# A change to a kernel

A Trainium2 kernel in Tile. Each change is traced through the code before it is run; then its result is given, and at the end why.

## The inputs

From the reference program:

~~~python
D_MODEL = 1024
BATCH = 1
SEQ = 1024
DEPTH = 2
CHUNK = 64
Q_BLOCK = 128
N_A_LAYERS = DEPTH // 2
N_B_LAYERS = DEPTH - N_A_LAYERS
HEAD_DIM = 64
FOX_HEADS = D_MODEL // HEAD_DIM
DIFF_HEADS = D_MODEL // (2 * HEAD_DIM)
DIFF_V_DIM = 2 * HEAD_DIM
D_FF = 2816
CONV_WIDTH = 3
ROPE_THETA = 10000.0
LN_EPS = 1e-5
RMS_EPS = 1e-5
DN_ALPHA = (2 * DEPTH) ** 0.25
DN_BETA = (8 * DEPTH) ** -0.25
kernel_name = 'yoco_fox_diffattn_convffn_deepnorm'
_drawn_inputs = setup_inputs
def setup_inputs(seed: int = 0) -> dict:
    key = jax.random.key(seed)
    ks = jax.random.split(key, 20)
    d = D_MODEL
    f32 = jnp.float32
    nrm = lambda k, shape, sc: jax.random.normal(k, shape, f32) * sc
    return {
        'x': jax.random.normal(ks[0], (BATCH, SEQ, d), f32),
        'a_w_in': nrm(ks[1], (N_A_LAYERS, d, 3 * d + FOX_HEADS), d ** -0.5),
        'a_b_f': jax.random.uniform(ks[2], (N_A_LAYERS, FOX_HEADS), f32, 1.0, 6.0),
        'a_w_out': nrm(ks[3], (N_A_LAYERS, d, d), DN_BETA * d ** -0.5),
        'kv_w': nrm(ks[4], (d, 2 * DIFF_HEADS * HEAD_DIM + DIFF_HEADS * DIFF_V_DIM), d ** -0.5),
        'b_w_q': nrm(ks[5], (N_B_LAYERS, d, 2 * DIFF_HEADS * HEAD_DIM), d ** -0.5),
        'b_lambda': nrm(ks[6], (N_B_LAYERS, 4, HEAD_DIM), 0.1),
        'b_subln_g': 1.0 + nrm(ks[7], (N_B_LAYERS, DIFF_V_DIM), 0.02),
        'b_w_out': nrm(ks[8], (N_B_LAYERS, DIFF_HEADS * DIFF_V_DIM, d), DN_BETA * d ** -0.5),
        'ffn_w_in': nrm(ks[9], (DEPTH, d, 2 * D_FF), d ** -0.5),
        'ffn_conv_w': nrm(ks[10], (DEPTH, CONV_WIDTH, 2 * D_FF), CONV_WIDTH ** -0.5),
        'ffn_conv_b': nrm(ks[11], (DEPTH, 2 * D_FF), 0.02),
        'ffn_w_out': nrm(ks[12], (DEPTH, D_FF, d), DN_BETA * D_FF ** -0.5),
        'ln_attn_g': 1.0 + nrm(ks[13], (DEPTH, d), 0.02),
        'ln_attn_b': nrm(ks[14], (DEPTH, d), 0.02),
        'ln_ffn_g': 1.0 + nrm(ks[15], (DEPTH, d), 0.02),
        'ln_ffn_b': nrm(ks[16], (DEPTH, d), 0.02),
    }
def setup_inputs(seed=0):
    import zlib
    import numpy as np
    out = dict(_drawn_inputs(seed))
    spreads = {}
    factors = {'b_subln_g': 8.0, 'ffn_conv_b': 5.87}
    for name, (base, spread) in spreads.items():
        noise = np.random.default_rng([zlib.crc32(name.encode()), seed]).standard_normal(out[name].shape)
        drawn = base * np.exp(spread * noise) if base else spread * noise
        out[name] = __import__('jax').numpy.asarray(drawn.astype(out[name].dtype))
    for name, factor in factors.items():
        out[name] = (out[name] * factor).astype(out[name].dtype)
    return out
~~~

## The kernel

This version passes the check below.

~~~python
import math
from contextlib import ExitStack
import numpy as np
import concourse.bass as bass
from concourse import mybir
from concourse.masks import make_identity
from concourse._compat import with_exitstack
F32 = mybir.dt.float32
F32R = mybir.dt.float32r
AF = mybir.ActivationFunctionType
ALU = mybir.AluOpType
AX = mybir.AxisListType
PSUM = bass.MemoryType.PSUM
DRAM = bass.MemoryType.DRAM
P = 128
S = 1024
D = 1024
KT = D // P
NT = S // P
HD = 64
NHA = 16
NHB = 8
FF = 2816
NH = FF // P
EPS = 1e-5
ALPHA = 4 ** 0.25
LAMBDA_INIT = 0.8 - 0.6 * math.exp(-0.3 * 1)
BIG = 1e30
class Weave:
    def __init__(self):
        self.clock = 0.0
        self.at = {}
    def run(self, *streams):
        live = [dict(gen=g, total=t, ahead=a, done=0.0, cond=None) for g, t, a in streams]
        while live:
            best, when = None, None
            for st in live:
                r = st["cond"]() if st["cond"] else 0.0
                if r is None:
                    continue
                r = max(r, self.clock)
                key = (r, st["done"] / st["total"] - st["ahead"])
                if best is None or key < when:
                    best, when = st, key
            self.clock = when[0]
            best["cond"] = None
            c = next(best["gen"], None)
            if c is None:
                live.remove(best)
            elif callable(c):
                best["cond"] = c
            else:
                self.clock += c
                best["done"] += c
    def after(self, key, lat=0.0):
        return lambda: None if key not in self.at else self.at[key] + lat
def plain(gen):
    for _ in gen:
        pass
def take(gen, n):
    for _ in range(n):
        c = next(gen, None)
        if c is None:
            return
        yield c
@with_exitstack
def trunk_kernel(ctx, tc, A):
    nc = tc.nc
    f32 = lambda ap: ap.bitcast(F32)
    def move(out, in_):
        nc.sync.dma_start(out=f32(out) if out.dtype == F32R else out, in_=f32(in_) if in_.dtype == F32R else in_)
    def pools(*names, side=None):
        st = ExitStack()
        kw = {"side": side} if side else {}
        return st, [st.enter_context(tc.tile_pool(name=n, bufs=1, reuse_waits="tile", **kw)) for n in names]
    const = ctx.enter_context(tc.tile_pool(name="const", bufs=1))
    wpool = ctx.enter_context(tc.tile_pool(name="wpool", bufs=3))
    sm = ctx.enter_context(tc.tile_pool(name="sm", bufs=6))
    psum = ctx.enter_context(tc.tile_pool(name="psum", bufs=2, space=PSUM))
    dram = ctx.enter_context(tc.tile_pool(name="dram", bufs=1, space=DRAM))
    ident = const.tile([P, P], F32, name="ident")
    make_identity(nc, ident)
    ident_r = const.tile([P, P], F32R, name="ident_r")
    nc.vector.tensor_copy(ident_r, ident)
    mask_f = const.tile([P, P], F32, name="mask_f")
    mask_a = const.tile([P, P], F32R, name="mask_a")
    nc.gpsimd.memset(mask_f, 0.0)
    nc.gpsimd.affine_select(out=mask_f, in_=mask_f, pattern=[[-1, P]], compare_op=ALU.is_ge,
                            fill=BIG, base=0, channel_multiplier=1)
    nc.vector.tensor_copy(mask_a, mask_f)
    mask_b = const.tile([P, 64], F32R, name="mask_b")
    nc.gpsimd.memset(mask_f[:, 0:64], 0.0)
    nc.gpsimd.memset(mask_f[0:64, 0:64], BIG)
    nc.vector.tensor_copy(mask_b, mask_f[:, 0:64])
    mhalf = const.tile([P, 1], F32, name="mhalf")
    nc.gpsimd.memset(mhalf, -0.5)
    qk_scale = const.tile([P, 1], F32, name="qk_scale")
    nc.vector.memset(qk_scale[0:HD], -0.125)
    nc.vector.memset(qk_scale[HD:P], 1.0)
    xh = [None, None]
    xl = [None, None]
    def new_x(pool):
        for s in range(2):
            xh[s] = pool.tile([P, KT, 512], F32R, name=f"xh{s}", tag=f"xh{s}")
            xl[s] = pool.tile([P, KT, 512], F32R, name=f"xl{s}", tag=f"xl{s}")
    def xcols(parts, k, t0, n):
        s, o = divmod(t0, 512)
        return parts[s][:, k, o:o + n]
    def round_to(eng, out, in_):
        if eng == "act":
            nc.scalar.copy(out, in_)
        elif eng == "dve":
            nc.vector.tensor_copy(out, in_)
        else:
            nc.gpsimd.tensor_scalar(out, in_, 1.0, 0.0, ALU.mult, ALU.add)
    def sub(eng, out, a, b):
        e = nc.vector if eng == "dve" else nc.gpsimd
        e.tensor_tensor(out, a, b, ALU.subtract)
    def split_w(src, eng, n=1024, into=None):
        raw = wpool.tile([P, n], F32, name="raw", tag="raw", bufs=2)
        nc.sync.dma_start(out=raw, in_=src)
        if into is None:
            into = (wpool.tile([P, n], F32R, name="whi", tag="whi"), wpool.tile([P, n], F32R, name="wlo", tag="wlo"))
        round_to(eng[0], into[0], raw)
        sub(eng[1], into[1], raw, f32(into[0]))
        return into
    def mm3_steps(ps, pairs, every, cost):
        n = 3 * len(pairs)
        i = 0
        for lh, ll, rh, rl in pairs:
            for a, b in ((lh, rh), (lh, rl), (ll, rh)):
                nc.tensor.matmul(ps, a, b, start=(i == 0), stop=(i == n - 1))
                i += 1
                if i % every == 0:
                    yield every * cost
    def mm3(ps, pairs):
        plain(mm3_steps(ps, pairs, 3, 0.0))
    def x_half(w, s):
        return [(w[0][:, k * P:(k + 1) * P], w[1][:, k * P:(k + 1) * P], xh[s][:, k, :], xl[s][:, k, :])
                for k in range(KT)]
    def layer_norm(y, g_bc, b_bc):
        st = sm.tile([P, 2, 6], F32, name="st", tag="st", bufs=3)
        for h in range(2):
            nc.vector.bn_stats(st[:, h, :], y[:, h * 512:(h + 1) * 512])
        mv = sm.tile([P, 2], F32, name="mv", tag="mv", bufs=3)
        nc.vector.bn_aggr(mv, st.rearrange("p a b -> p (a b)"))
        rs = sm.tile([P, 1], F32, name="rs", tag="rs", bufs=3)
        nc.gpsimd.tensor_scalar(rs, mv[:, 1:2], 1.0, EPS, ALU.mult, ALU.add)
        nc.gpsimd.tensor_tensor(rs, rs, mhalf, ALU.pow)
        nm = sm.tile([P, 1], F32, name="nm", tag="nm", bufs=3)
        nc.gpsimd.tensor_scalar(nm, mv[:, 0:1], rs, -1.0, ALU.mult, ALU.mult)
        nc.scalar.activation(y, y, AF.Identity, bias=nm, scale=rs)
        nc.vector.tensor_tensor(y, y, g_bc, ALU.mult)
        nc.vector.tensor_tensor(y, y, b_bc, ALU.add)
    def x_from(y, t):
        s, o = divmod(t * P, 512)
        for g in range(2):
            ps = psum.tile([P, 4, P], F32, name="tps", tag="T")
            for k in range(4):
                nc.tensor.transpose(ps[:, k, :], y[:, (4 * g + k) * P:(4 * g + k + 1) * P], ident)
            hi = xh[s][:, 4 * g:4 * g + 4, o:o + P]
            lo = xl[s][:, 4 * g:4 * g + 4, o:o + P]
            nc.scalar.copy(hi, ps)
            nc.vector.tensor_tensor(lo, ps, f32(hi), ALU.subtract)
    def bc_row(dst, src):
        nc.sync.dma_start(out=dst, in_=src.partition_broadcast(P))
    class OutProj:
        def __init__(self, xp, w_src, oT_d, parts, res, x_d, y, g_bc, b_bc, ln):
            self.xp, self.w_src, self.oT_d, self.parts, self.res, self.x_d = xp, w_src, oT_d, parts, res, x_d
            self.y, self.g_bc, self.b_bc, self.ln = y, g_bc, b_bc, ln
        def start(self):
            self.ws = []
            for s in range(2):
                hi = self.xp.tile([P, 4, D], F32R, name=f"wo_hi{s}", tag=f"xh{s}")
                lo = self.xp.tile([P, 4, D], F32R, name=f"wo_lo{s}", tag=f"xl{s}")
                for k in range(4):
                    split_w(self.w_src[4 * s + k], ("gps", "dve"), into=(hi[:, k, :], lo[:, k, :]))
                    self.ws.append((hi[:, k, :], lo[:, k, :]))
            bc_row(self.g_bc, A["lnp"][self.ln])
            bc_row(self.b_bc, A["lnp"][self.ln + 1])
        def tile(self, t):
            oraw = wpool.tile([P, KT, P], F32, name="oraw", tag="raw", bufs=2)
            src = self.oT_d[:, :, t * P:(t + 1) * P].rearrange("k p s -> p k s")
            for k0, k1 in self.parts:
                nc.sync.dma_start(out=oraw[:, k0:k1, :], in_=src[:, k0:k1, :])
            oh = wpool.tile([P, KT, P], F32R, name="oh", tag="whi")
            ol = wpool.tile([P, KT, P], F32R, name="ol", tag="wlo")
            round_to("act", oh, oraw)
            sub("dve", ol, oraw, f32(oh))
            y = self.y[t % 2]
            nc.sync.dma_start(out=y, in_=self.res[t])
            for h in range(2):
                ps = psum.tile([P, 512], F32, name="op", tag="D")
                c = slice(h * 512, (h + 1) * 512)
                yield from mm3_steps(ps, [(oh[:, k, :], ol[:, k, :], self.ws[k][0][:, c], self.ws[k][1][:, c])
                                          for k in range(KT)], 6, 216)
                nc.vector.scalar_tensor_tensor(y[:, c], y[:, c], ALPHA, ps, ALU.mult, ALU.add)
            layer_norm(y, self.g_bc, self.b_bc)
            nc.sync.dma_start(out=self.x_d[t], in_=y)
        def stream(self, W, ready):
            yield W.after("dense")
            self.start()
            for t in range(NT - 2):
                yield ready(t)
                yield from self.tile(t)
    def ffn(layer, op, xp, y_lo, rest, tail):
        Y = {t: y_lo[0].tile([P, D], F32, name=f"y{t}") for t in range(y_lo[1])}
        new_x(xp)
        for t in range(y_lo[1]):
            nc.sync.dma_start(out=Y[t], in_=op.x_d[t])
        plain(op.tile(NT - 2))
        for t in range(4):
            x_from(Y[t], t)
        plain(op.tile(NT - 1))
        x_from(Y[4], 4)
        fp = yp = cw = cb = None
        def late_y():
            for t in range(5, NT):
                if t in Y:
                    x_from(Y[t], t)
                elif t >= NT - 2:
                    x_from(op.y[t % 2], t)
        def hidden(i):
            nonlocal fp, yp, cw, cb
            ws = [split_w(A["w1"][layer, i + half * NH], ("act", "dve")) for half in range(2)]
            us = [psum.tile([P, S], F32, name="u", tag="S") for half in range(2)]
            if i == 0:
                for s in range(2):
                    for half in range(2):
                        mm3(us[half][:, s * 512:(s + 1) * 512], x_half(ws[half], s))
                    if s == 0:
                        late_y()
                        fp, yp = rest()
                        cw = fp.tile([P, 3, 2 * NH], F32, name="cw")
                        cb = fp.tile([P, 2 * NH], F32, name="cb")
                        nc.sync.dma_start(out=cw, in_=A["cw"][layer])
                        nc.sync.dma_start(out=cb, in_=A["cb"][layer])
                        for t in range(y_lo[1], NT):
                            Y[t] = yp.tile([P, D], F32, name=f"y{t}")
                            nc.sync.dma_start(out=Y[t], in_=op.x_d[t])
            else:
                for half in range(2):
                    for s in range(2):
                        mm3(us[half][:, s * 512:(s + 1) * 512], x_half(ws[half], s))
            ts = []
            for half in range(2):
                c = i + half * NH
                u = us[half]
                t = fp.tile([P, S], F32, name="t", tag="t", bufs=3)
                nc.scalar.activation(t, u, AF.Identity, bias=cb[:, c:c + 1], scale=cw[:, 2, c:c + 1])
                for j in (1, 2):
                    nc.vector.scalar_tensor_tensor(t[:, j:], u[:, :S - j], cw[:, 2 - j, c:c + 1], t[:, j:],
                                                   ALU.mult, ALU.add)
                ts.append(t)
            nc.scalar.activation(ts[0], ts[0], AF.Silu)
            nc.vector.tensor_tensor(ts[0], ts[0], ts[1], ALU.mult)
            hi = fp.tile([P, S], F32R, name="hh", tag="hh", bufs=4)
            lo = fp.tile([P, S], F32R, name="hl", tag="hl", bufs=4)
            round_to("act", hi, ts[0])
            sub("gps", lo, ts[0], f32(hi))
            return hi, lo
        def down(c, hs, first, wide):
            ws = []
            for n, i in enumerate(c):
                into = None if n >= 2 else (fp.tile([P, D], F32R, name="w2hi", tag="w2hi", bufs=2),
                                            fp.tile([P, D], F32R, name="w2lo", tag="w2lo", bufs=2))
                ws.append(split_w(A["w2"][layer, i], ("act", "gps"), into=into))
            for t in range(NT):
                tt = slice(t * P, (t + 1) * P)
                if wide:
                    ps = psum.tile([P, S], F32, name="dn", tag="S")
                for h in range(2):
                    cc = slice(h * 512, (h + 1) * 512)
                    o = ps[:, cc] if wide else psum.tile([P, 512], F32, name="dn", tag="D" if h else "T")
                    mm3(o, [(hs[n][0][:, tt], hs[n][1][:, tt], ws[n][0][:, cc], ws[n][1][:, cc])
                            for n in range(len(c))])
                    if first:
                        nc.vector.scalar_tensor_tensor(Y[t][:, cc], Y[t][:, cc], ALPHA, o, ALU.mult, ALU.add)
                    elif not wide:
                        nc.vector.tensor_tensor(Y[t][:, cc], Y[t][:, cc], o, ALU.add)
                if wide:
                    nc.vector.tensor_tensor(Y[t], Y[t], ps, ALU.add)
                yield t
        chunks = [(2 * i, 2 * i + 1) for i in range(NH // 2 - 2)] + [tuple(range(NH - 4, NH))]
        prev = None
        for n, c in enumerate(chunks):
            hs = [hidden(c[0])]
            if prev:
                plain(down(*prev, False))
            hs += [hidden(i) for i in c[1:]]
            prev = (c, hs, n == 0)
        g_bc = yp.tile([P, D], F32, name="g_bc")
        b_bc = yp.tile([P, D], F32, name="b_bc")
        bc_row(g_bc, A["lnp"][4 * layer + 2])
        bc_row(b_bc, A["lnp"][4 * layer + 3])
        if layer == 0:
            new_x(xp)
        for t in down(*prev, True):
            layer_norm(Y[t], g_bc, b_bc)
            tail(t, Y[t])
    x1_d = [dram.tile([P, D], F32, name=f"x1d{t}") for t in range(NT)]
    x2_d = [dram.tile([P, D], F32, name=f"x2d{t}") for t in range(NT)]
    x3_d = [dram.tile([P, D], F32, name=f"x3d{t}") for t in range(NT)]
    def fox(xp, pool, top):
        oT_d = dram.tile([KT, P, S], F32, name="oTd")
        q_d = [dram.tile([HD, 2, S], F32R, name=f"qd{h}") for h in range(NHA)]
        k_d = [dram.tile([HD, 2, S], F32R, name=f"kd{h}") for h in range(NHA)]
        v_d = [dram.tile([P, 4, NT, P], F32R, name=f"vd{g}") for g in range(NHA // 4)]
        c_d = dram.tile([NHA, S], F32, name="cd")
        PT = 5
        scratch = lambda shape, nm: pool.tile(shape, F32, name=nm, tag="pt", bufs=PT)
        def load_x(s, k):
            raw = scratch([P, 512], "xraw")
            nc.sync.dma_start(out=raw, in_=A["xT"][:, k, s * 512:(s + 1) * 512])
            round_to("act", xh[s][:, k, :], raw)
            sub("dve", xl[s][:, k, :], raw, f32(xh[s][:, k, :]))
        new_x(xp)
        bf_bc = pool.tile([P, NHA], F32, name="bf_bc")
        fz = pool.tile([P, NT, NHA], F32, name="fz")
        def v_group(g):
            n = 256 + (NHA if g == 0 else 0)
            per = 3 if g == 0 else 4
            src = A["av0"] if g == 0 else A["av"]
            wv = []
            for c in range(0, KT, per):
                m = min(per, KT - c) * n
                i = c // per if g == 0 else 2 * (g - 1) + c // per
                wv.append(split_w(src[i, :, :m], ("gps", "gps"), m))
                if g == 0 and c == 0:
                    for k in range(3):
                        load_x(0, k)
            if g == 0:
                for s, k in [(0, k) for k in range(3, KT)] + [(1, k) for k in range(KT)]:
                    load_x(s, k)
                bc_row(bf_bc, A["b_f"])
            def prs(t, ks):
                out = []
                for k in ks:
                    w, o = wv[k // per], (k % per) * n
                    out.append((xcols(xh, k, t * P, P), xcols(xl, k, t * P, P), w[0][:, o:o + n], w[1][:, o:o + n]))
                return out
            first = []
            if g == 0:
                first = [psum.tile([P, 512], F32, name="vp", tag="D" if t < 2 else "T") for t in range(4)]
                for k in range(KT):
                    for t in range(4):
                        (lh, ll, rh, rl), = prs(t, [k])
                        for i, (a, b) in enumerate(((lh, rh), (lh, rl), (ll, rh))):
                            nc.tensor.matmul(first[t][:, :n], a, b, start=k == 0 and i == 0, stop=k == KT - 1 and i == 2)
            for t in range(NT):
                if first:
                    ps = first.pop(0)
                    yield 24 * 116
                else:
                    ps = psum.tile([P, 512], F32, name="vp", tag="D")
                    yield from mm3_steps(ps[:, :n], prs(t, range(KT)), 8, 116 if g == 0 else 109)
                if g == 0:
                    nc.vector.tensor_tensor(fz[:, t, :], ps[:, 256:n], bf_bc, ALU.add)
                vt = const.tile([P, 4, 2, HD], F32R, name="vt", tag="vt", bufs=2)
                sv = ps[:, 0:256].rearrange("p (h d) -> p h d", h=4)
                nc.scalar.copy(vt[:, :, 0, :], sv)
                nc.vector.tensor_tensor(vt[:, :, 1, :], sv, f32(vt[:, :, 0, :]), ALU.subtract)
                move(out=v_d[g][:, :, t, :], in_=vt.rearrange("p h a d -> p h (a d)"))
                end = W.clock
                yield lambda end=end: end + 1000
        def gates():
            n = NT * NHA
            z = fz.rearrange("p t h -> p (t h)")
            na, u, e, r, l = (scratch([P, n], f"g{i}") for i in range(5))
            nc.vector.scalar_tensor_tensor(na, z, -1.0, z, ALU.mult, ALU.min)
            nc.scalar.activation(e, na, AF.Exp)
            nc.vector.tensor_scalar(u, e, 1.0, None, ALU.add)
            nc.scalar.activation(l, u, AF.Ln)
            nc.vector.tensor_scalar(na, u, -1.0, None, ALU.add)
            nc.vector.tensor_tensor(e, e, na, ALU.subtract)
            nc.vector.reciprocal(r, u)
            nc.vector.tensor_tensor(e, e, r, ALU.mult)
            nc.vector.tensor_tensor(l, l, e, ALU.add)
            nc.vector.tensor_scalar(z, z, 0.0, None, ALU.min)
            nc.vector.tensor_tensor(z, z, l, ALU.subtract)
            ps = psum.tile([P, S], F32, name="gps", tag="S")
            for t in range(NT):
                nc.tensor.transpose(ps[:NHA, t * P:(t + 1) * P], fz[:, t, :], ident)
            ls = scratch([NHA, S], "ls")
            nc.vector.tensor_copy(ls, ps[:NHA, :])
            one = scratch([NHA, S], "one")
            nc.vector.memset(one, 1.0)
            c = scratch([NHA, S], "c")
            nc.vector.tensor_tensor_scan(out=c, data0=one, data1=ls, initial=0.0, op0=ALU.mult, op1=ALU.add)
            nc.sync.dma_start(out=c_d, in_=c)
        def qk(h):
            w = split_w(A["aqk"][h], ("gps", "gps"))
            hl = top.tile([P, 2, S], F32R, name="hl", tag="hl")
            for s in range(2):
                cs = slice(s * 512, (s + 1) * 512)
                ps = psum.tile([P, 512], F32, name="pj", tag="D")
                yield from mm3_steps(ps, x_half(w, s), 6, 216)
                nc.scalar.mul(hl[:, 0, cs], ps, qk_scale)
                nc.vector.scalar_tensor_tensor(hl[:, 1, cs], ps, qk_scale, f32(hl[:, 0, cs]), ALU.mult, ALU.subtract)
                move(out=q_d[h][:, :, cs], in_=hl[0:HD, :, cs])
                move(out=k_d[h][:, :, cs], in_=hl[HD:P, :, cs])
                end = W.clock
                if s == 1:
                    W.at["qk", h] = end
                yield lambda: end + 1400
        oTs = {}
        W = Weave()
        def load(h):
            q2 = pool.tile([P, S], F32R, name="q2", tag="q2", bufs=2)
            ka = pool.tile([P, S], F32R, name="ka", tag="ka", bufs=2)
            kb = pool.tile([P, S], F32R, name="kb", tag="kb", bufs=2)
            move(out=q2, in_=q_d[h].rearrange("p l s -> (p l) s"))
            for n, kk in enumerate((ka, kb)):
                move(out=kk, in_=k_d[h][:, n:n + 1, :].broadcast_to([HD, 2, S]))
            vv = pool.tile([P, NT, P], F32R, name="vv", tag="vv", bufs=3)
            move(out=vv, in_=v_d[h // 4][:, h % 4, :, :])
            cbc = pool.tile([P, S], F32, name="cbc", tag="cb", bufs=2)
            bc_row(cbc, c_d[h])
            if h % 2 == 0:
                oTs[h // 2] = pool.tile([P, S], F32, name="oT", tag="oT", bufs=2)
            return q2, ka, kb, cbc, vv, oTs[h // 2]
        def scores(i, q2, ka, kb, cbc):
            w = (i + 1) * P
            ps = psum.tile([P, S], F32, name="sc", tag="S")
            for c0 in range(0, w, 512):
                n = min(512, w - c0)
                dg = c0 + n == w
                nc.tensor.matmul(ps[:, c0:c0 + n], q2[:, i * P:w], ka[:, c0:c0 + n], start=True, stop=False)
                nc.tensor.matmul(ps[:, c0:c0 + n], q2[:, i * P:w], kb[:, c0:c0 + n], start=False, stop=not dg)
                if dg:
                    nc.tensor.matmul(ps[:, w - P:w], ident_r, mask_a, start=False, stop=True)
            pt = scratch([P, S], "pt")
            mn = sm.tile([P, 1], F32, name="mn", tag="mn")
            nc.vector.tensor_tensor_reduce(out=pt[:, :w], in0=ps[:, :w], in1=cbc[:, :w], op0=ALU.add,
                                           op1=ALU.min, scale=1.0, scalar=3e38, accum_out=mn)
            rs = sm.tile([P, 1], F32, name="rsum", tag="rsum")
            nc.scalar.activation(pt[:, :w], pt[:, :w], AF.Exp, bias=mn, scale=-1.0, accum_out=rs)
            rr = sm.tile([P, 1], F32, name="rr", tag="rr")
            nc.vector.reciprocal(rr, rs)
            nc.gpsimd.tensor_scalar(pt[:, :w], pt[:, :w], rr, 1.0, ALU.mult, ALU.mult)
            return pt
        def value(h, j, pts, vv, oT):
            pv = psum.tile([P, 256], F32, name="pv", tag="D")
            def up(g):
                a, b = 2 * g, 2 * g + 1
                blocks = [(a, 0), (a, 1), (b, 0), (b, 1)] if g < j else [(a, 0), (a, 1), (b, 1)]
                tp = psum.tile([P, 512], F32, name="tp", tag="T")
                for n, (k, q) in enumerate(blocks):
                    nc.tensor.transpose(tp[:, n * P:(n + 1) * P], pts[q][:, k * P:(k + 1) * P], ident)
                n = len(blocks) * P
                th = pool.tile([P, 512], F32R, name="th", tag="th", bufs=3)
                tl = pool.tile([P, 512], F32R, name="tl", tag="tl", bufs=3)
                nc.scalar.copy(th[:, :n], tp[:, :n])
                nc.vector.tensor_tensor(tl[:, :n], tp[:, :n], f32(th[:, :n]), ALU.subtract)
                return (th, tl), W.clock + 436 + 2500
            def down(g, ts):
                for m, t in enumerate(ts):
                    nc.tensor.matmul(pv, vv[:, 2 * g, :], t[:, 0:256], start=(g == 0 and m == 0), stop=False)
                for m, t in enumerate(ts):
                    if g < j:
                        nc.tensor.matmul(pv, vv[:, 2 * g + 1, :], t[:, 256:512], start=False, stop=False)
                    else:
                        nc.tensor.matmul(pv[:, P:256], vv[:, 2 * g + 1, :], t[:, 256:384], start=False, stop=m == 1)
            wait = []
            for g in range(j + 1):
                if g >= 2:
                    yield lambda: wait[0][2]
                    down(*wait.pop(0)[:2])
                    yield 436
                ts, r = up(g)
                yield 436
                wait.append((g, ts, r))
            while wait:
                yield lambda: wait[0][2]
                down(*wait.pop(0)[:2])
                yield 436
            bot = pool.tile([P, 256], F32, name="bot", tag="bot", bufs=2)
            nc.scalar.copy(bot[HD:P, :], pv[HD:P, :])
            r = (h % 2) * HD
            c = slice(j * 256, (j + 1) * 256)
            nc.vector.tensor_tensor(oT[r:r + HD, c], pv[0:HD, :], bot[HD:P, :], ALU.add)
            if h == NHA - 1:
                nc.sync.dma_start(out=oT_d[h // 2, :, c], in_=oT[:, c])
            elif h % 2 == 1 and j == NT // 2 - 1:
                nc.sync.dma_start(out=oT_d[h // 2], in_=oT)
        heads = {}
        def score_stream():
            for h in range(NHA):
                if h == 0:
                    yield W.after(("qk", 0), 7000)
                    heads[0] = load(0)
                q2, ka, kb, cbc, vv, oT = heads[h]
                for i in range(NT):
                    if i == 4 and h + 1 < NHA:
                        yield W.after(("qk", h + 1), 2000)
                        heads[h + 1] = load(h + 1)
                    u = h * 4 + i // 2
                    n = h * NT + i
                    if i % 2 == 0 and u >= 2:
                        yield W.after(("val", u - 2))
                    if n >= 2:
                        yield W.after(("sfree", n - 2))
                    W.at["sm", u, i % 2] = (scores(i, q2, ka, kb, cbc), W.clock)
                    cost = 108 * (i + 1) + 107
                    W.at["sfree", n] = W.clock + cost + 400 + 160 * (i + 1)
                    W.at["smt", u, i % 2] = W.clock + cost + 1500 + 600 * (i + 1)
                    yield cost
        def value_stream():
            for u in range(NHA * 4):
                h, j = divmod(u, 4)
                for q in range(2):
                    yield W.after(("smt", u, q))
                pts = [W.at["sm", u, q][0] for q in range(2)]
                yield from value(h, j, pts, heads[h][4], heads[h][5])
                W.at["val", u] = W.clock
        def dense():
            yield from v_group(0)
            gates()
            yield from qk(0)
            for g in range(4):
                nxt = v_group(g + 1) if g < 3 else iter(())
                for h in range(4 * g + 1, min(4 * g + 5, NHA)):
                    yield from take(nxt, 8)
                    if h == 4 * g + 4:
                        yield from nxt
                    yield from qk(h)
            W.at["dense"] = W.clock
        y = top.tile([P, 2, D], F32, name="yw", tag="hl")
        op = OutProj(xp, A["awo"], oT_d, ((0, KT - 1), (KT - 1, KT)), [A["x"][t * P:(t + 1) * P, :] for t in range(NT)],
                     x1_d, [y[:, 0, :], y[:, 1, :]], top.tile([P, D], F32, name="g_bc"),
                     top.tile([P, D], F32, name="b_bc"), 0)
        W.run((dense(), 250000.0, 0.12), (score_stream(), 16 * 4750.0, 0.0), (value_stream(), 16 * 8700.0, 0.0),
              (op.stream(W, lambda t: W.after(("val", 60 + t // 2), 6000)), 83000.0, -2.0))
        return op
    v1_d = [dram.tile([P, 2, NT, 2 * P], F32R, name=f"b_v{p}") for p in range(NHB // 2)]
    def b_v(p, clock, tiles=range(NT), wv=[None]):
        if tiles[0] == 0:
            wv[0] = [split_w(A["bv"][2 * p + n], ("gps", "gps") if p > 1 else ("act", "dve")) for n in range(2)]
        for t in tiles:
            ps = psum.tile([P, 256], F32, name="vp", tag="D")
            prs = []
            for k in range(KT):
                w, o = wv[0][k // 4], (k % 4) * 256
                prs.append((xcols(xh, k, t * P, P), xcols(xl, k, t * P, P), w[0][:, o:o + 256], w[1][:, o:o + 256]))
            yield from mm3_steps(ps, prs, 8, 109)
            vt = const.tile([P, 2, 2, P], F32R, name="vt", tag="vt", bufs=2)
            src = ps.rearrange("p (h d) -> p h d", h=2)
            nc.scalar.copy(vt[:, :, 0, :], src)
            nc.vector.tensor_tensor(vt[:, :, 1, :], src, f32(vt[:, :, 0, :]), ALU.subtract)
            move(out=v1_d[p][:, :, t, :], in_=vt.rearrange("p h a d -> p h (a d)"))
            end = clock()
            yield lambda end=end: end + 1000
    def diff(xp, pool, big, keep):
        oT_d = dram.tile([KT, P, S], F32, name="oT2d")
        q_d = [dram.tile([HD, 2, 2, S], F32R, name=f"b_qd{h}") for h in range(NHB)]
        k_d = [dram.tile([HD, 2, 2, S], F32R, name=f"b_kd{h}") for h in range(NHB)]
        cosT = keep.tile([P, S], F32, name="cosT", tag="cosT")
        sinT = keep.tile([P, S], F32, name="sinT", tag="sinT")
        nc.sync.dma_start(out=cosT, in_=A["cosT"])
        nc.sync.dma_start(out=sinT, in_=A["sinT"])
        lp = big.tile([P, 4 * HD], F32, name="lp", tag="pt", bufs=5)
        bc_row(lp, A["lam"])
        lr = const.tile([P, 2], F32, name="lr")
        lj = big.tile([P, HD], F32, name="lj", tag="pt", bufs=5)
        for m in range(2):
            nc.vector.tensor_tensor_reduce(out=lj, in0=lp[:, 2 * m * HD:(2 * m + 1) * HD],
                                           in1=lp[:, (2 * m + 1) * HD:(2 * m + 2) * HD], op0=ALU.mult, op1=ALU.add,
                                           scale=1.0, scalar=0.0, accum_out=lr[:, m:m + 1])
        nc.scalar.activation(lr, lr, AF.Exp)
        nlam = const.tile([P, 1], F32, name="nlam")
        nc.vector.tensor_tensor(nlam, lr[:, 1:2], lr[:, 0:1], ALU.subtract)
        nc.vector.tensor_scalar(nlam, nlam, -LAMBDA_INIT, None, ALU.add)
        gsub = const.tile([P, 1], F32, name="gsub")
        nc.sync.dma_start(out=gsub, in_=A["subln"])
        nc.vector.tensor_scalar(gsub, gsub, 1.0 - LAMBDA_INIT, None, ALU.mult)
        def b_qk(h):
            for src, is_q in ((A["bk"], False), (A["bq"], True)):
                w = split_w(src[h], ("act", "dve") if h == 0 else ("gps", "gps"))
                c = -0.125 if is_q else 1.0
                t = keep.tile([P, S], F32, name="rt", tag="rt")
                tr = keep.tile([P, S], F32, name="rr_", tag="rr_")
                hl = pool.tile([P, 2, S], F32R, name="hl", tag="hl")
                for s in range(2):
                    cs = slice(s * 512, (s + 1) * 512)
                    ps = psum.tile([P, 512], F32, name="pj", tag="D")
                    yield from mm3_steps(ps, x_half(w, s), 6, 216)
                    nc.scalar.mul(tr[0:HD, cs], ps[HD:P, :], c)
                    nc.scalar.mul(tr[HD:P, cs], ps[0:HD, :], c)
                    nc.vector.scalar_tensor_tensor(t[:, cs], ps, c, cosT[:, cs], ALU.mult, ALU.mult)
                    nc.gpsimd.tensor_tensor(tr[:, cs], tr[:, cs], sinT[:, cs], ALU.mult)
                    nc.vector.tensor_tensor(t[:, cs], t[:, cs], tr[:, cs], ALU.add)
                    nc.scalar.copy(hl[:, 0, cs], t[:, cs])
                    nc.vector.tensor_tensor(hl[:, 1, cs], t[:, cs], f32(hl[:, 0, cs]), ALU.subtract)
                    for b in range(2):
                        move(out=(q_d if is_q else k_d)[h][:, b, :, cs], in_=hl[b * HD:(b + 1) * HD, :, cs])
                    end = W.clock
                    if s == 1 and is_q:
                        W.at["qk", h] = end
                    yield lambda: end + 900
        def load(h):
            kas, kbs = [], []
            for m in range(2):
                ka = big.tile([P, S], F32R, name="ka", tag="ka", bufs=3)
                kb = big.tile([P, S], F32R, name="kb", tag="kb", bufs=3)
                rows = k_d[h][32 * m:32 * m + 32].rearrange("c b l s -> (c b) l s")
                for n, kk in enumerate((ka, kb)):
                    move(out=kk, in_=rows[:, n:n + 1, :].broadcast_to([HD, 2, S]))
                kas.append(ka)
                kbs.append(kb)
            vv = big.tile([P, NT, 2, P], F32R, name="vv", tag="vv", bufs=2)
            move(out=vv.rearrange("p t a d -> p t (a d)"), in_=v1_d[h // 2][:, h % 2, :, :])
            return kas, kbs, vv
        def load_q(h, i):
            q2s = []
            for m in range(2):
                q2 = big.tile([P, 256], F32R, name="q2", tag="q2", bufs=4)
                rows = q_d[h][32 * m:32 * m + 32].rearrange("c b l s -> (c b l) s")
                move(out=q2, in_=rows[:, i * P:i * P + 256])
                q2s.append(q2)
            return q2s
        def scores(i, q, ka, kb):
            w = (i + 1) * P
            ps = psum.tile([P, S], F32, name="sc", tag="S")
            for c0 in range(0, w, 512):
                n = min(512, w - c0)
                dg = c0 + n == w
                nc.tensor.matmul(ps[:, c0:c0 + n], q, ka[:, c0:c0 + n], start=True, stop=False)
                nc.tensor.matmul(ps[:, c0:c0 + n], q, kb[:, c0:c0 + n], start=False, stop=not dg)
                if dg:
                    nc.tensor.matmul(ps[:, w - 64:w], ident_r, mask_b, start=False, stop=True)
            mn = sm.tile([P, 1], F32, name="mn", tag="mn")
            nc.vector.tensor_reduce(mn, ps[:, :w], AX.X, ALU.min)
            pt = big.tile([P, S], F32, name="pt", tag="pt", bufs=5)
            rs = sm.tile([P, 1], F32, name="rsum", tag="rsum")
            nc.scalar.activation(pt[:, :w], ps[:, :w], AF.Exp, bias=mn, scale=-1.0, accum_out=rs)
            rr = sm.tile([P, 1], F32, name="rr", tag="rr")
            nc.vector.reciprocal(rr, rs)
            return pt, rr
        def combine(i, one, two):
            w = (i + 1) * P
            nc.gpsimd.tensor_scalar(two[0][:, :w], two[0][:, :w], two[1], nlam, ALU.mult, ALU.mult)
            nc.vector.scalar_tensor_tensor(one[0][:, :w], one[0][:, :w], one[1], two[0][:, :w], ALU.mult, ALU.add)
            return one[0]
        def value(h, i, pt, vv):
            pv = psum.tile([P, 2, P], F32, name="pv", tag="D")
            nk = i + 1
            def up(g):
                n = min(4, nk - g)
                tp = psum.tile([P, 512], F32, name="tp", tag="T")
                for k in range(n):
                    nc.tensor.transpose(tp[:, k * P:(k + 1) * P], pt[:, (g + k) * P:(g + k + 1) * P], ident)
                th = pool.tile([P, 512], F32R, name="th", tag="th", bufs=3)
                tl = pool.tile([P, 512], F32R, name="tl", tag="tl", bufs=3)
                nc.scalar.copy(th[:, :n * P], tp[:, :n * P])
                nc.vector.tensor_tensor(tl[:, :n * P], tp[:, :n * P], f32(th[:, :n * P]), ALU.subtract)
                return (th, tl), W.clock + 109 * n + 500 + 300 * n
            def down(g, ts):
                th, tl = ts
                for k in range(min(4, nk - g)):
                    kk = g + k
                    nc.tensor.matmul(pv.rearrange("p a d -> p (a d)"), th[:, k * P:(k + 1) * P],
                                     vv[:, kk, :, :].rearrange("p a d -> p (a d)"), start=(kk == 0), stop=False)
                    nc.tensor.matmul(pv[:, 0, :], tl[:, k * P:(k + 1) * P], vv[:, kk, 0, :],
                                     start=False, stop=(kk == nk - 1))
            wait = []
            for g in range(0, nk, 4):
                ts, r = up(g)
                yield 109 * min(4, nk - g)
                wait.append((g, ts, r))
            while wait:
                yield lambda: wait[0][2]
                g, ts, _ = wait.pop(0)
                down(g, ts)
                yield 216 * min(4, nk - g)
            o = pool.tile([P, P], F32, name="o", tag="o", bufs=2)
            nc.scalar.copy(o, pv[:, 1, :])
            nc.vector.tensor_tensor(o, o, pv[:, 0, :], ALU.add)
            ss = sm.tile([P, 1], F32, name="ss", tag="ss")
            sq = pool.tile([P, P], F32, name="sq", tag="sq", bufs=2)
            nc.scalar.activation(sq, o, AF.Square, accum_out=ss)
            rs = sm.tile([P, 1], F32, name="rsq", tag="rsq", bufs=3)
            nc.gpsimd.tensor_scalar(rs, ss, 1.0 / P, EPS, ALU.mult, ALU.add)
            nc.gpsimd.tensor_tensor(rs, rs, mhalf, ALU.pow)
            nc.scalar.mul(o, o, rs)
            W.at["o", h, i] = W.clock + 4500
            outs[h, i] = o
        def out_stream():
            for h in range(NHB):
                for i in range(NT):
                    yield W.after(("o", h, i))
                    tp = psum.tile([P, P], F32, name="otp", tag="T")
                    nc.tensor.transpose(tp, outs.pop((h, i)), ident)
                    ot = pool.tile([P, P], F32, name="ot", tag="ot", bufs=2)
                    nc.scalar.mul(ot, tp, gsub)
                    nc.sync.dma_start(out=oT_d[h, :, i * P:(i + 1) * P], in_=ot)
                    W.at["out", h, i] = W.clock
                    yield 109
        outs, heads = {}, {}
        def score_stream():
            for h in range(NHB):
                if h == 0:
                    yield W.after(("qk", 0), 7000)
                    heads[0] = load(0)
                    heads[0, 0] = load_q(0, 0)
                kas, kbs, vv = heads[h]
                for i in range(NT):
                    if i == 4 and h + 1 < NHB:
                        yield W.after(("qk", h + 1), 2000)
                        heads[h + 1] = load(h + 1)
                    n = h * NT + i
                    if i % 2 == 0 and n + 2 < NHB * NT:
                        heads[(n + 2) // NT, (i + 2) % NT] = load_q((n + 2) // NT, (i + 2) % NT)
                    if n >= 2:
                        yield W.after(("val", n - 2))
                    got = []
                    for m in range(2):
                        if n:
                            yield W.after(("sfree", n - 1, m))
                        q = heads[h, i - i % 2][m][:, (i % 2) * P:(i % 2 + 1) * P]
                        got.append(scores(i, q, kas[m], kbs[m]))
                        cost = 108 * (i + 1) + 60
                        W.at["sfree", n, m] = W.clock + cost + 600 + 300 * (i + 1)
                        yield cost
                    W.at["sm", n] = combine(i, *got)
                    W.at["smt", n] = W.clock + 1500 + 600 * (i + 1)
        def value_stream():
            for h in range(NHB):
                for i in range(NT):
                    n = h * NT + i
                    yield W.after(("smt", n))
                    if n >= 2:
                        yield W.after(("out", (n - 2) // NT, (n - 2) % NT))
                    yield from value(h, i, W.at["sm", n], heads[h][2])
                    W.at["val", n] = W.clock
        def dense():
            clock = lambda: W.clock
            yield from b_v(0, clock, range(6, NT))
            yield from b_qk(0)
            for p in range(NHB // 2):
                nxt = b_v(p + 1, clock) if p < NHB // 2 - 1 else iter(())
                for h in range(2 * p + 1, min(2 * p + 3, NHB)):
                    yield from take(nxt, 16)
                    if h == 2 * p + 2:
                        yield from nxt
                    yield from b_qk(h)
            W.at["dense"] = W.clock
        W = Weave()
        op = OutProj(xp, A["bwo"], oT_d, ((0, KT),), x2_d, x3_d, [], None, None, 4)
        def finish():
            op.y = [keep.tile([P, D], F32, name="yw", tag=n) for n in ("rt", "rr_")]
            op.g_bc = keep.tile([P, D], F32, name="g_bc", tag="cosT")
            op.b_bc = keep.tile([P, D], F32, name="b_bc", tag="sinT")
            yield from op.stream(W, lambda t: W.after(("out", NHB - 1, t), 5000))
        W.run((dense(), 250000.0, 0.12), (score_stream(), 8 * 9300.0, 0.0), (value_stream(), 8 * 11700.0, 0.0),
              (out_stream(), 64 * 109.0, 0.0), (finish(), 83000.0, -2.0))
        return op
    st_xa, (xp,) = pools("x_a", side="right")
    st_top, (top,) = pools("att_a2", side="right")
    st_a, (pool,) = pools("att_a")
    op = fox(xp, pool, top)
    st_a.close()
    st_xb, (xp,) = pools("x_b")
    st_y, (y_lo,) = pools("y_a")
    open_f = []
    def rest_a():
        st_top.close()
        st_xa.close()
        st, ps = pools("ffn_a", "y_a2", side="right")
        open_f.append(st)
        return ps
    pend = []
    def tail_a(t, y):
        nc.sync.dma_start(out=x2_d[t], in_=y)
        pend.append((y, t))
        if t:
            x_from(*pend.pop(0))
        if t == NT - 1:
            plain(b_v(0, lambda: 0.0, range(0, 6)))
            x_from(*pend.pop(0))
    ffn(0, op, xp, (y_lo, 6), rest_a, tail_a)
    open_f.pop().close()
    st_y.close()
    st_k, (keep,) = pools("b_keep")
    st_l, (pool,) = pools("att_b2")
    st_r, (big,) = pools("att_b1", side="right")
    op = diff(xp, pool, big, keep)
    st_l.close()
    st_r.close()
    st_xc, (xp,) = pools("x_c", side="right")
    st_y, (y_lo,) = pools("y_b", side="right")
    def rest_b():
        st_k.close()
        st_xb.close()
        st, ps = pools("ffn_b", "y_b2")
        open_f.append(st)
        return ps
    ffn(1, op, xp, (y_lo, 6), rest_b, lambda t, y: nc.sync.dma_start(out=A["out"][t * P:(t + 1) * P, :], in_=y))
    open_f.pop().close()
    st_y.close()
    st_xc.close()
def _layout(i):
    def cols(w, n):
        k, m = w.shape
        return w.reshape(k // P, P, m // n, n).transpose(2, 1, 0, 3).reshape(m // n, P, (k // P) * n)
    def vcols(w):
        return w.reshape(2, 4, P, -1, 256).transpose(3, 0, 2, 1, 4).reshape(-1, P, 1024)
    def pair(a, b):
        k = a.shape[0]
        return np.stack([a.reshape(k, -1, HD), b.reshape(k, -1, HD)], 2).reshape(k, -1)
    def halves(w):
        k = w.shape[0]
        return w.reshape(k, 2, NHB, 2, HD // 2).transpose(0, 2, 3, 1, 4).reshape(k, -1)
    aw, kv, bq = i["a_w_in"][0], i["kv_w"], i["b_w_q"][0]
    lg, lb, fg, fb = i["ln_attn_g"], i["ln_attn_b"], i["ln_ffn_g"], i["ln_ffn_b"]
    w0 = np.concatenate([aw[:, 2 * D:2 * D + 256], aw[:, 3 * D:]], 1).reshape(KT, P, -1)
    w0 = np.concatenate([w0, np.zeros_like(w0[:1])])
    av0 = w0.reshape(3, 3, P, -1).transpose(0, 2, 1, 3).reshape(3, P, -1)
    inv = (1.0 / (np.float32(10000.0) ** (np.arange(0, HD, 2, dtype=np.float32) / np.float32(HD)))).astype(np.float32)
    ang = np.arange(S, dtype=np.float32)[None, :] * inv[:, None]
    cos, sin = np.cos(ang), np.sin(ang)
    out = {
        "xT": i["x"][0].T.reshape(KT, P, S).transpose(1, 0, 2),
        "x": i["x"][0],
        "aqk": cols(pair(aw[:, 0:D], aw[:, D:2 * D]), P),
        "av0": av0,
        "av": vcols(aw[:, 2 * D + 256:3 * D]),
        "b_f": i["a_b_f"][0],
        "awo": i["a_w_out"][0].reshape(KT, P, D),
        "bk": cols(halves(kv[:, 0:1024]), P),
        "bq": cols(halves(bq), P),
        "bv": vcols(kv[:, 1024:2048]),
        "lam": i["b_lambda"][0].reshape(-1),
        "subln": i["b_subln_g"][0].reshape(P, 1),
        "bwo": i["b_w_out"][0].reshape(KT, P, D),
        "w1": np.stack([cols(i["ffn_w_in"][n], P) for n in range(2)]),
        "w2": i["ffn_w_out"].reshape(2, NH, P, D),
        "cw": i["ffn_conv_w"].reshape(2, 3, 2 * NH, P).transpose(0, 3, 1, 2),
        "cb": i["ffn_conv_b"].reshape(2, 2 * NH, P).transpose(0, 2, 1),
        "lnp": np.stack([lg[0], lb[0], fg[0], fb[0], lg[1], lb[1], fg[1], fb[1]]),
        "cosT": np.concatenate([cos, cos, cos, cos]),
        "sinT": np.concatenate([-sin, -sin, sin, sin]),
    }
    return {k: np.ascontiguousarray(v) for k, v in out.items()}
def kernel(**inputs):
    import concourse.bacc as _bacc
    import concourse.tile as _tile
    from concourse.bass_utils import run_bass_kernel_spmd as _run
    nc = _bacc.Bacc("TRN2", target_bir_lowering=False, num_devices=1)
    arrays, aps = {}, {}
    for name, a in _layout({k: np.asarray(v) for k, v in inputs.items()}).items():
        arrays[f"in_{name}_dram"] = a
        aps[name] = nc.dram_tensor(f"in_{name}_dram", a.shape, mybir.dt.from_np(a.dtype), kind="ExternalInput").ap()
    aps["out"] = nc.dram_tensor("out_0_dram", (S, D), F32, kind="ExternalOutput").ap()
    with _tile.TileContext(nc) as tc:
        trunk_kernel(tc, aps)
    r = _run(nc, [arrays], core_ids=[0])
    return r.results[0]["out_0_dram"].reshape(1, S, D)
~~~

## The check

Each version is built for the chip and then run in the instruction-level simulator with its race detector on. The run must end, and the outputs must be finite and agree with the reference within bounds. A version can fail by a data race, a semaphore race, a deadlock, NaN or inf, wrong values, a read of memory that it has not written, or a refusal by the build. The simulator fills memory that was never written with NaN and refuses most reads of bytes that still belong to an earlier tile. Tile gives a tile its slot at its first write; tiles of one tag take their slots in the order in which the code first writes them, while other ready work may be reordered; a deadlock over slots is found when the kernel is built.

## Change 1, to the kernel above

~~~diff
--- before.py
+++ after.py
@@ -12,6 +12,8 @@
 AX = mybir.AxisListType
 PSUM = bass.MemoryType.PSUM
 DRAM = bass.MemoryType.DRAM
+TA = dict(t=2500.0, f0=400.0, f1=160.0, s0=1500.0, s1=600.0, d=1400.0, a=0.12, v=0.0)
+TB = dict(t0=500.0, t1=300.0, f0=600.0, f1=300.0, s0=1500.0, s1=600.0, d=900.0, o=4500.0, a=0.12, v=0.0)
 P = 128
 S = 1024
 D = 1024
@@ -402,7 +404,7 @@
                 end = W.clock
                 if s == 1:
                     W.at["qk", h] = end
-                yield lambda: end + 1400
+                yield lambda: end + TA["d"]
         oTs = {}
         W = Weave()
         def load(h):
@@ -452,7 +454,7 @@
                 tl = pool.tile([P, 512], F32R, name="tl", tag="tl", bufs=3)
                 nc.scalar.copy(th[:, :n], tp[:, :n])
                 nc.vector.tensor_tensor(tl[:, :n], tp[:, :n], f32(th[:, :n]), ALU.subtract)
-                return (th, tl), W.clock + 436 + 2500
+                return (th, tl), W.clock + 436 + TA["t"]
             def down(g, ts):
                 for m, t in enumerate(ts):
                     nc.tensor.matmul(pv, vv[:, 2 * g, :], t[:, 0:256], start=(g == 0 and m == 0), stop=False)
@@ -502,8 +504,8 @@
                         yield W.after(("sfree", n - 2))
                     W.at["sm", u, i % 2] = (scores(i, q2, ka, kb, cbc), W.clock)
                     cost = 108 * (i + 1) + 107
-                    W.at["sfree", n] = W.clock + cost + 400 + 160 * (i + 1)
-                    W.at["smt", u, i % 2] = W.clock + cost + 1500 + 600 * (i + 1)
+                    W.at["sfree", n] = W.clock + cost + TA["f0"] + TA["f1"] * (i + 1)
+                    W.at["smt", u, i % 2] = W.clock + cost + TA["s0"] + TA["s1"] * (i + 1)
                     yield cost
         def value_stream():
             for u in range(NHA * 4):
@@ -529,7 +531,7 @@
         op = OutProj(xp, A["awo"], oT_d, ((0, KT - 1), (KT - 1, KT)), [A["x"][t * P:(t + 1) * P, :] for t in range(NT)],
                      x1_d, [y[:, 0, :], y[:, 1, :]], top.tile([P, D], F32, name="g_bc"),
                      top.tile([P, D], F32, name="b_bc"), 0)
-        W.run((dense(), 250000.0, 0.12), (score_stream(), 16 * 4750.0, 0.0), (value_stream(), 16 * 8700.0, 0.0),
+        W.run((dense(), 250000.0, TA["a"]), (score_stream(), 16 * 4750.0, 0.0), (value_stream(), 16 * 8700.0, TA["v"]),
               (op.stream(W, lambda t: W.after(("val", 60 + t // 2), 6000)), 83000.0, -2.0))
         return op
     v1_d = [dram.tile([P, 2, NT, 2 * P], F32R, name=f"b_v{p}") for p in range(NHB // 2)]
@@ -596,7 +598,7 @@
                     end = W.clock
                     if s == 1 and is_q:
                         W.at["qk", h] = end
-                    yield lambda: end + 900
+                    yield lambda: end + TB["d"]
         def load(h):
             kas, kbs = [], []
             for m in range(2):
@@ -629,10 +631,10 @@
                 if dg:
                     nc.tensor.matmul(ps[:, w - 64:w], ident_r, mask_b, start=False, stop=True)
             mn = sm.tile([P, 1], F32, name="mn", tag="mn")
-            nc.vector.tensor_reduce(mn, ps[:, :w], AX.X, ALU.min)
             pt = big.tile([P, S], F32, name="pt", tag="pt", bufs=5)
+            nc.vector.tensor_scalar(pt[:, :w], ps[:, :w], 1.0, None, ALU.mult, ALU.min, accum_out=mn)
             rs = sm.tile([P, 1], F32, name="rsum", tag="rsum")
-            nc.scalar.activation(pt[:, :w], ps[:, :w], AF.Exp, bias=mn, scale=-1.0, accum_out=rs)
+            nc.scalar.activation(pt[:, :w], pt[:, :w], AF.Exp, bias=mn, scale=-1.0, accum_out=rs)
             rr = sm.tile([P, 1], F32, name="rr", tag="rr")
             nc.vector.reciprocal(rr, rs)
             return pt, rr
@@ -653,7 +655,7 @@
                 tl = pool.tile([P, 512], F32R, name="tl", tag="tl", bufs=3)
                 nc.scalar.copy(th[:, :n * P], tp[:, :n * P])
                 nc.vector.tensor_tensor(tl[:, :n * P], tp[:, :n * P], f32(th[:, :n * P]), ALU.subtract)
-                return (th, tl), W.clock + 109 * n + 500 + 300 * n
+                return (th, tl), W.clock + 109 * n + TB["t0"] + TB["t1"] * n
             def down(g, ts):
                 th, tl = ts
                 for k in range(min(4, nk - g)):
@@ -682,7 +684,7 @@
             nc.gpsimd.tensor_scalar(rs, ss, 1.0 / P, EPS, ALU.mult, ALU.add)
             nc.gpsimd.tensor_tensor(rs, rs, mhalf, ALU.pow)
             nc.scalar.mul(o, o, rs)
-            W.at["o", h, i] = W.clock + 4500
+            W.at["o", h, i] = W.clock + TB["o"]
             outs[h, i] = o
         def out_stream():
             for h in range(NHB):
@@ -719,10 +721,10 @@
                         q = heads[h, i - i % 2][m][:, (i % 2) * P:(i % 2 + 1) * P]
                         got.append(scores(i, q, kas[m], kbs[m]))
                         cost = 108 * (i + 1) + 60
-                        W.at["sfree", n, m] = W.clock + cost + 600 + 300 * (i + 1)
+                        W.at["sfree", n, m] = W.clock + cost + TB["f0"] + TB["f1"] * (i + 1)
                         yield cost
                     W.at["sm", n] = combine(i, *got)
-                    W.at["smt", n] = W.clock + 1500 + 600 * (i + 1)
+                    W.at["smt", n] = W.clock + TB["s0"] + TB["s1"] * (i + 1)
         def value_stream():
             for h in range(NHB):
                 for i in range(NT):
@@ -751,7 +753,7 @@
             op.g_bc = keep.tile([P, D], F32, name="g_bc", tag="cosT")
             op.b_bc = keep.tile([P, D], F32, name="b_bc", tag="sinT")
             yield from op.stream(W, lambda t: W.after(("out", NHB - 1, t), 5000))
-        W.run((dense(), 250000.0, 0.12), (score_stream(), 8 * 9300.0, 0.0), (value_stream(), 8 * 11700.0, 0.0),
+        W.run((dense(), 250000.0, TB["a"]), (score_stream(), 8 * 9300.0, 0.0), (value_stream(), 8 * 11700.0, TB["v"]),
               (out_stream(), 64 * 109.0, 0.0), (finish(), 83000.0, -2.0))
         return op
     st_xa, (xp,) = pools("x_a", side="right")
@@ -851,7 +853,7 @@
         arrays[f"in_{name}_dram"] = a
         aps[name] = nc.dram_tensor(f"in_{name}_dram", a.shape, mybir.dt.from_np(a.dtype), kind="ExternalInput").ap()
     aps["out"] = nc.dram_tensor("out_0_dram", (S, D), F32, kind="ExternalOutput").ap()
-    with _tile.TileContext(nc) as tc:
+    with _tile.TileContext(nc, linearize=True) as tc:
         trunk_kernel(tc, aps)
     r = _run(nc, [arrays], core_ids=[0])
     return r.results[0]["out_0_dram"].reshape(1, S, D)
~~~

### Trace

1. Hunks, in order.
- `TA` and `TB` are new module-level dicts of floats.
- Fox `qk`, `up`, `sfree`, `smt` and `W.run` now read `TA["d"]`, `TA["t"]`, `TA["f0"]`, `TA["f1"]`, `TA["s0"]`, `TA["s1"]`, `TA["a"]`, `TA["v"]`.
- `diff` does the same with `TB` in `b_qk`, `up`, `W.at["o", ...]`, `sfree`, `smt` and `W.run`.
- `diff.scores`: `tensor_reduce` becomes `tensor_scalar(pt, ps, 1.0, None, mult, min, accum_out=mn)`, and the Exp now reads `pt` in place of `ps`. It touches PSUM tag `S`, tag `pt` (5 slots) and `mn`.
- `kernel`: `TileContext(nc, linearize=True)`. It touches the order of every instruction and so every tag's slots.

2. Do the constants change the weave? 1400 is `TA["d"]`, 2500 is `TA["t"]`, 400/160 are `f0`/`f1`, 1500/600 are `s0`/`s1`, 0.12 and 0.0 are `a` and `v`. In `diff`: 900 `d`, 500/300 `t0`/`t1`, 600/300 `f0`/`f1`, 1500/600 `s0`/`s1`, 4500 `o`. Each equals the literal it replaces, and no local name hides `TA` or `TB`. The emitted order of instructions is that of the earlier version.

3. The new `tensor_scalar`. It has one PSUM input `ps[:, :w]`, fp32, on VectorE, an SBUF output and a [128, 1] accumulator output. One PSUM tensor input is within VectorE's rule. With w = 1024 the read spans two banks, both of one `S` tile. `x * 1.0` leaves the value; a masked column holds about 1e30, finite.
Is `mn` the minimum? With `scalar2` None, `min` appears to be the reduction. The Trainium skill does not say what the accumulator starts from. Were it 0, `mn` would be min(0, row minimum), and exp(mn - s) stays a shifted softmax that divides out through `rs`, as long as the scores are of ordinary size. Either reading gives finite, normalised rows.

4. Exp in place: `activation(pt, pt, Exp, bias=mn, scale=-1.0, accum_out=rs)` reads what the vector instruction wrote, an ordinary tracked dependency across engines. `ps` is now released after the vector read. For i = 0 the width is 128, for i = 7 it is 1024, and both instructions use the same `:w`. No byte past `w` is read: `value` transposes blocks 0..i only.

5. Tag `pt` in `diff`, in emitted order. Scores n waits for `("val", n - 2)`, so at scores n one result of n-1 and the two new tiles are live: three of five. `lp` and `lj` have their last use before the first scores. This tag fits without any reordering.

6. Now `linearize=True`. The name indicates that instructions are kept in the order in which the code writes them, so no ready work moves ahead of an instruction that lacks a slot. Question: does each tag fit its slots in strict written order?
- `whi`/`wlo`, 3 slots: two from `v_group` or `b_v` plus one from `qk` or `b_qk` is three. The last `down` holds two, and `b_v(0)` comes after its last matmul.
- `D`, 2 slots: one for the dense stream and one `pv`. `OutProj` starts after `dense`.
- Fox `pt`: two tiles each of units u-1 and u, four of five.
- Fox `ka`, `kb`, `q2`, 2 slots: one per head, heads h and h+1.
- Fox `hl`, 1 slot: `y` is first written only in `op.tile`, after the last `qk`.
- `th`/`tl`: at most two of three.
- `diff` `o`: the wait on `("out", n - 2)` holds it to two.
- `diff` `q2`, 4 slots: at even n the pair for n and the pair for n+2, four.

7. `diff` `ka` and `kb` are left, with `bufs=3`. `load(h)` runs `for m in range(2)`, making two `ka` and two `kb` per head. `score_stream` calls `heads[0] = load(0)`: ka(0,0) and ka(0,1) take slots 0 and 1. Scores i = 0..3 of head 0 read them. At i == 4, `heads[h + 1] = load(h + 1)` comes before the scores of i = 4.
- m = 0: ka(1,0) takes slot 2, and kb(1,0) likewise.
- m = 1: the first write of ka(1,1) needs a fourth slot. Slot 0 is ka(0,0), slot 1 ka(0,1), slot 2 ka(1,0).

8. Is one of these finished by then? `got.append(scores(i, q, kas[m], kbs[m]))` reads ka(0,0) and ka(0,1) for i = 4, 5, 6, 7, all written after `load(1)`. ka(1,0) is first read in head 1. None is free. The tile that should go first, ka(0,0), has its last read in scores i = 7, m = 0, which in written order follows the `move` that waits for it.

9. How did the earlier version get by? The DMA into ka(1,1) had no slot, and the scheduler let other ready work go first: the scores i = 4..7 with m = 0, after which slot 0 was free. `linearize=True` removes exactly that freedom.

10. Would a weaker meaning, written order only within each engine, save it? The `move` for ka(1,1) is on `nc.sync`. Behind it on that queue is `load_q` at n = 4, which fetches the q2 pair for i = 6 and 7. PE could do scores 4 and 5 from the pair loaded at n = 2, but scores 6 and 7 need the pair behind the stuck DMA, and ka(0,0) is released only after score 7. The cycle stands: the ka(1,1) DMA waits for score 7, score 7 for its q2, and that q2 for the queue.

11. Remaining places. The ffn tags in written order: `t` 2 of 3; `hh`/`hl` hold four for the last chunk, and for a middle chunk two of `prev` plus one from `hidden(c[0])`. `S` holds two `u` tiles, and the narrow `down` uses `D` and `T`. All fit.

12. Weighing. The constants are neutral, and the `tensor_scalar` looks legal with a tolerable result. The finding is a fourth `ka` against three slots with its release later in the written order, on every schedule that keeps that order. It is met while the kernel is being built, before any value is computed. The forecast is a deadlock over slots in `diff`'s `load(1)`; what remains open is whether `linearize` is really as strict as its name.

Verdict before the run: it deadlocks (chance of passing: 7 in 100).

### Result

The version deadlocked.

~~~text
DeadlockException: Deadlock detected!
Tile ka_12634 (needed by I-12636, InstDMACopy from kernel.py::73) is waiting for a slot of tag 'ka' (without tag= or offset=, a tile's tag is its name) of pool 'att_b1' (bufs=3); all of that tag's slots are held by ka_12165, ka_12169, ka_12630.
If the tiles on a line above must be live at the same time, raise bufs= for their tag or give some of them another tag.
  line 856, in kernel: with _tile.TileContext(nc, linearize=True) as tc:
~~~

## Trying a fix

Steps 7 and 8 found this: ka_12165, ka_12169 and ka_12630 are ka(0,0), ka(0,1) and ka(1,0), and ka_12634 is ka(1,1). A repair must write the fourth ka and kb after scores i = 7, m = 0. SBUF is nearly full, which speaks against a fourth slot.

~~~diff
--- before.py
+++ after.py
@@ -602,15 +602,16 @@
         def load(h):
             kas, kbs = [], []
-            for m in range(2):
-                ka = big.tile([P, S], F32R, name="ka", tag="ka", bufs=3)
-                kb = big.tile([P, S], F32R, name="kb", tag="kb", bufs=3)
-                rows = k_d[h][32 * m:32 * m + 32].rearrange("c b l s -> (c b) l s")
-                for n, kk in enumerate((ka, kb)):
-                    move(out=kk, in_=rows[:, n:n + 1, :].broadcast_to([HD, 2, S]))
-                kas.append(ka)
-                kbs.append(kb)
+            load_k(h, 0, kas, kbs)
             vv = big.tile([P, NT, 2, P], F32R, name="vv", tag="vv", bufs=2)
             move(out=vv.rearrange("p t a d -> p t (a d)"), in_=v1_d[h // 2][:, h % 2, :, :])
             return kas, kbs, vv
+        def load_k(h, m, kas, kbs):
+            ka = big.tile([P, S], F32R, name="ka", tag="ka", bufs=3)
+            kb = big.tile([P, S], F32R, name="kb", tag="kb", bufs=3)
+            rows = k_d[h][32 * m:32 * m + 32].rearrange("c b l s -> (c b) l s")
+            for n, kk in enumerate((ka, kb)):
+                move(out=kk, in_=rows[:, n:n + 1, :].broadcast_to([HD, 2, S]))
+            kas.append(ka)
+            kbs.append(kb)
         def load_q(h, i):
             q2s = []
@@ -704,4 +705,5 @@
                     yield W.after(("qk", 0), 7000)
                     heads[0] = load(0)
+                    load_k(0, 1, *heads[0][:2])
                     heads[0, 0] = load_q(0, 0)
                 kas, kbs, vv = heads[h]
@@ -721,4 +723,6 @@
                         q = heads[h, i - i % 2][m][:, (i % 2) * P:(i % 2 + 1) * P]
                         got.append(scores(i, q, kas[m], kbs[m]))
+                        if m == 0 and i == NT - 1 and h + 1 < NHB:
+                            load_k(h + 1, 1, *heads[h + 1][:2])
                         cost = 108 * (i + 1) + 60
                         W.at["sfree", n, m] = W.clock + cost + TB["f0"] + TB["f1"] * (i + 1)
~~~

At most three ka and three kb are now live in written order: the m = 1 pair of head h + 1 follows the last read of the m = 0 pair of head h, and the next m = 0 pair follows the last read of head h's m = 1 pair. No space is added and linearize=True stays. The risks are a later tag that depended on reordering, in the rest of diff or ffn(1), and the start value of the new accumulator, none of which has run yet. Chance of passing: 77 in 100.

The patched version passed the check.

The pass confirms that every tag now fits its slots with `linearize=True` kept, `OutProj` and `ffn(1)` included; it was not run on a chip. The patch cures the fault. It gives up only the early place of the m = 1 load, whose tile had no slot there. "A repair must write the fourth ka and kb after scores i = 7" is too strong: dropping `linearize=True` is another place to mend.

## Why change 1 failed

The rule, from the message and the stated check: a tile waits until a slot of its tag is free, and a kernel whose order never frees one is refused at build. Before the change these `ka` lines were protected because Tile could let ready scores go ahead of the waiting DMA. That `linearize` forbids this is read from its name and the two runs. The patched version needs no overtaking, since the release now stands before the write that waits for it.

On a chip. The build stops while the instructions are being ordered, so no program exists and nothing reaches a chip.

The trace in hindsight. The forecast was right. Steps 7 and 8 decided it.

Step 9 is false in "the scores i = 4..7 with m = 0, after which slot 0 was free": slots of `S` and `pt` go in written order, so the m = 1 scores of i = 4..6 must go ahead too. The `load_q` at n = 4 must go ahead as well.

Step 6 is false in "two from `v_group`": `v_group(0)` takes three (c = 0, 3, 6); it still fits, since `qk(0)` comes later. Its "one for the dense stream" on `D` is false there too: `first` in `v_group(0)` holds two `D` tiles, which fits because no `pv` is written until after `qk(0)`.

The strictness of `linearize` was a guess from its name; the failing run supports it, and the patched version shows that the written order is enough once `ka` and `kb` fit. The pass also clears step 3's `tensor_scalar` in the simulator, though not what its accumulator starts from.

To carry over. When a change makes Tile keep the written order, count at each first write of a tag the new tile and the earlier tiles of that tag whose last use is written later, and compare the count with `bufs`, above all where a prefetch for the next head stands in the middle of the current head's loop and `bufs` is less than two full sets.
